# A change to a kernel

A Trainium2 kernel in Tile. Each change is traced through the code before it is run; then its result is given, and at the end why.

## The inputs

From the reference program:

~~~python
D_MODEL = 1024
BATCH = 1
SEQ = 128
DEPTH = 2
DEC_BATCH = 1
DEC_SEQ = 256
PAST_LEN = 128
GRID_W = 64
HEAD_DIM = 64
NA_HEADS = 4
NA_WIN_ROWS = 8
NA_WIN_COLS = 16
DIFF_HEADS = 4
DIFF_QK_DIM = 32
DIFF_V_DIM = 64
MLA_HEADS = 4
MLA_NOPE = 64
MLA_ROPE = 32
MLA_V = 64
MLA_KV_RANK = 128
SGU_GROUPS = 4
SGU_GROUP_DIM = 64
SGU_CHUNK = 128
D_FF = 4 * D_MODEL
ROPE_BASE = 10000.0
QBLOCK = 128
EPS = 1e-6
NEG_INF = -1e30
WIDTH_A = NA_HEADS * HEAD_DIM
WIDTH_B = DIFF_HEADS * DIFF_V_DIM
WIDTH_C = MLA_HEADS * MLA_V
WIDTH_D = SGU_GROUPS * SGU_GROUP_DIM
MIX_WIDTH = WIDTH_A + WIDTH_B + WIDTH_C + WIDTH_D
DIFF_QK_W = DIFF_HEADS * 2 * DIFF_QK_DIM
MLA_Q_W = MLA_HEADS * (MLA_NOPE + MLA_ROPE)
IN_SPLITS = (WIDTH_A, WIDTH_A, WIDTH_A, DIFF_QK_W, DIFF_QK_W, WIDTH_B,
             MLA_Q_W, MLA_KV_RANK, MLA_ROPE, WIDTH_D, WIDTH_D)
IN_COLS = 3 * WIDTH_A + 2 * DIFF_QK_W + WIDTH_B + MLA_Q_W + MLA_KV_RANK + MLA_ROPE + 2 * WIDTH_D
_first_inputs = setup_inputs
~~~

The reference program's inputs, by name, type and shape:

~~~text
x_prompt: float32 [1, 128, 1024]
x_sample: float32 [1, 256, 1024]
cache_na_k: float32 [1, 2, 4, 128, 64]
cache_na_v: float32 [1, 2, 4, 128, 64]
cache_diff_k: float32 [1, 2, 4, 128, 64]
cache_diff_v: float32 [1, 2, 4, 128, 64]
cache_mla_ckv: float32 [1, 2, 128, 128]
cache_mla_kpe: float32 [1, 2, 128, 32]
c: float32 [1, 1024]
c_ctx: float32 [1024]
w_ada: float32 [2, 1024, 6144]
b_ada: float32 [2, 6144]
g_mix: float32 [2, 1024]
g_ffn: float32 [2, 1024]
w_in: float32 [2, 1024, 2592]
w_out: float32 [2, 1024, 1024]
na_rpb: float32 [2, 4, 15, 31]
diff_lq1: float32 [2, 32]
diff_lk1: float32 [2, 32]
diff_lq2: float32 [2, 32]
diff_lk2: float32 [2, 32]
diff_g_subln: float32 [2, 64]
mla_g_ckv: float32 [2, 128]
mla_w_uk: float32 [2, 128, 256]
mla_w_uv: float32 [2, 128, 256]
sgu_g: float32 [2, 4, 64]
sgu_w: float32 [2, 4, 128, 128]
sgu_b: float32 [2, 4, 128]
w_ff1: float32 [2, 1024, 4096]
w_ff2: float32 [2, 4096, 1024]
g_final: float32 [1024]
~~~

## The kernel

This version passes the check below. Parts that the changes do not touch are left out, as marked.

~~~python
import math
from itertools import chain
from contextlib import ExitStack
import numpy as np
import concourse.bass as bass
import concourse.tile as tile
from concourse import mybir
from concourse.masks import make_identity
from concourse._compat import with_exitstack
F32 = mybir.dt.float32
F32R = mybir.dt.float32r
AF = mybir.ActivationFunctionType
ALU = mybir.AluOpType
AX = mybir.AxisListType
PSUM = bass.MemoryType.PSUM
P = 128
L = 2
D = 1024
KD = D // P
TP = 128
TS = 256
T = TP + TS
TX = T + 2
FF = 4096
KF = FF // P
EPS = 1e-6
LAG = 2
FILL_A = (2.9, 0.34)
FILL_B = (4.5, 0.34)
FILL_C = (2.5, 0.7)
GRID_W = 64
NBT = 13
NV1 = 512
NV2 = 416
SC_A = 64.0 ** -0.5
SC_B = 32.0 ** -0.5
SC_C = 96.0 ** -0.5
GELU_C = 2.0 * math.sqrt(2.0 / math.pi)
GELU_A = 0.044715
_SMALL = [
    ("lam", 128), ("sgu_b", 256), ("sgu_w", 512), ("na_v", 256), ("diff_v", 256),
    ("ckv", 128), ("kpe", 128), ("w_uk", 256), ("w_uv", 256),
]
SM = {}
_o = 0
for _n, _w in _SMALL:
    SM[_n] = (_o, _o + _w)
    _o += _w
SMW = _o
_VEC = [("m", 16)] + [
    (f"{n}{l}", w) for l in range(L)
    for n, w in (("b_ada", 48), ("g_mix", 8), ("g_ffn", 8), ("g_sub", 1), ("g_ckv", 1), ("sgu_g", 2))
] + [("g_final", 8)]
VC = {}
_o = 0
# ... lines 56 to 58 left out
VCW = _o
_GLOBAL = [
# ... lines 61 to 63 left out
GL = {}
# ... lines 65 to 68 left out
GLW = _o
@with_exitstack
def hybrid_step(ctx: ExitStack, tc: tile.TileContext, I, O):
    nc = tc.nc
    const = ctx.enter_context(tc.tile_pool(name="const", bufs=1))
    lay = ctx.enter_context(tc.tile_pool(name="lay", bufs=2))
    wp = ctx.enter_context(tc.tile_pool(name="wp", bufs=1))
    act = ctx.enter_context(tc.tile_pool(name="act", bufs=1))
    wk = ctx.enter_context(tc.tile_pool(name="wk", bufs=2))
    ps = ctx.enter_context(tc.tile_pool(name="ps", bufs=1, space=PSUM))
    uid = [0]
    def nm(s):
        uid[0] += 1
        return f"{s}_{uid[0]}"
    def sb(pool, shape, tag, bufs=None, dt=F32):
        return pool.tile(shape, dt, name=nm(tag), tag=tag, bufs=bufs)
    def pst(tag, bufs, shape=(P, 512)):
        return ps.tile(list(shape), F32, name=nm(tag), tag=tag, bufs=bufs)
    def ps_mm():
        return pst("mm", 2)
    def ps_ada():
        return pst("ada", 1)
    def ps_s():
        return pst("s", 2)
    def ps_t():
        return pst("t", 2)
    def ps_o():
        return pst("o", 1)
    PAIRS = 24
    def pair(shape=(P, 2, T), dt=F32):
        n = shape[1] * shape[2]
        t = act.tile([P, n], dt, name=nm("pair"), tag="pair", bufs=PAIRS, padded_shape=[P, 2 * TX])
        return t.rearrange("p (a b) -> p a b", a=shape[1])
    def hiloX():
        t = pair([P, 2, TX], F32R)
        return t[:, 0, :], t[:, 1, :]
    def hilo():
        t = pair(dt=F32R)
        return t[:, 0, :], t[:, 1, :]
    nc.scalar.preload_act_table_set("natural_log_exp_and_others")
    vec = const.tile([P, VCW], F32, name="vec")
    nc.sync.dma_start(vec, I["vec"])
    x = const.tile([P, KD, T], F32, name="x")
    nc.sync.dma_start(x[:, 0:2, :], I["x"][:, 0:2, :])
    gl = const.tile([P, GLW], F32, name="gl")
    def V(n):
        a, b = VC[n]
        return vec[:, a:b]
    def G(n):
        a, b = GL[n]
        return gl[:, a:b]
    ident = const.tile([P, P], F32, name="ident")
    make_identity(nc, ident)
    ones = const.tile([P, P], F32, name="ones")
    nc.vector.memset(ones, 1.0)
    ones64 = const.tile([P, P], F32, name="ones64")
# ... lines 125 to 127 left out
    eps_t = const.tile([P, 1], F32, name="eps_t")
    nc.vector.memset(eps_t, EPS)
    mT = V("m").rearrange("p (k v) -> p k v", v=2)
    sT = const.tile([P, KD, 32], F32, name="sT")
    nc.vector.memset(sT, 0.0)
    sig = const.tile([P, KD, 2], F32, name="sig")
    nc.vector.tensor_scalar_max(sig, mT, -80.0)
    nc.scalar.activation(sig, sig, AF.Exp, scale=-1.0)
# ... lines 136 to 140 left out
    def load_layer(l):
        t = sb(lay, [P, SMW], "small", 1)
        nc.sync.dma_start(t, I["small"][l])
        small_sb[l] = t
    def S(l, n):
        a, b = SM[n]
        return small_sb[l][:, a:b]
    def load_raw(src, n):
        raw = wp.tile([P, n], F32, name=nm("raw"), tag="raw", bufs=7, padded_shape=[P, 1024])
        nc.sync.dma_start(raw, src)
        return raw
    def load_split(src, n, pool=False):
        raw = load_raw(src, n)
        hi = wp.tile([P, n], F32R, name=nm("whi"), tag="whi", bufs=4, padded_shape=[P, 1024])
        lo = wp.tile([P, n], F32R, name=nm("wlo"), tag="wlo", bufs=4, padded_shape=[P, 1024])
        nc.scalar.copy(hi, raw)
        (nc.gpsimd if pool else nc.vector).tensor_sub(lo, raw, hi.bitcast(F32))
        return hi, lo
    def split(src, hi, lo):
        nc.scalar.copy(hi, src)
        nc.vector.tensor_sub(lo, src, hi.bitcast(F32))
    def mm3(out, l, r, start, stop):
        nc.tensor.matmul(out, lhsT=l[0], rhs=r[0], start=start, stop=False)
        nc.tensor.matmul(out, lhsT=l[0], rhs=r[1], start=False, stop=False)
        nc.tensor.matmul(out, lhsT=l[1], rhs=r[0], start=False, stop=stop)
    E = {}
    todo = []
    def fill(n=1):
        for _ in range(n):
            while todo:
                try:
                    next(todo[0])
                    break
                except StopIteration:
                    todo.pop(0)
    def ada_done(l, g):
        while (l, g) not in E:
            fill()
        return E[l, g]
    def ada(l, g):
        acc = ps_ada()
        for k in range(KD):
            raw = [load_raw(I["w_ada"][l, g, k, h], 1024) for h in range(2)]
            for j in range(4):
                nc.tensor.matmul(
                    acc[32 * j:32 * j + 32, :],
                    lhsT=sT[:, k, :],
                    rhs=raw[j // 2][:, (j % 2) * 512:(j % 2) * 512 + 512],
                    start=(k == 0), stop=(k == KD - 1),
                )
            yield
        e = sb(wk, [P, 512], "pc", 3)
        nc.scalar.copy(e, acc)
        tp = ps_t()
        for b in range(4):
            nc.tensor.transpose(tp[:, b * P:(b + 1) * P], e[:, b * P:(b + 1) * P], ident)
        eT = sb(lay, [P, 16, 2], f"eT{g}")
        bias = V(f"b_ada{l}")[:, 16 * g:16 * g + 16]
        nc.vector.tensor_tensor(
            eT.rearrange("p (j b) v -> p j b v", j=4),
            tp.rearrange("p (b j q) -> p j b q", b=4, j=4)[:, :, :, 0:2],
            bias.rearrange("p (j b o) -> p j b o", j=4, o=1).to_broadcast([P, 4, 4, 2]),
            ALU.add,
        )
        E[l, g] = eT
    def silu_rows():
        t = sb(act, [P, 2 * D], "kC", 1)
        nc.sync.dma_start(t, I["m_rows"])
        for c in range(0, 2 * D, 512):
            u = sb(wk, [P, 512], "pc", 3)
            nc.vector.tensor_scalar_max(u, t[:, c:c + 512], -40.0)
            nc.scalar.activation(u, u, AF.Exp, scale=-1.0)
            nc.scalar.activation(u, u, AF.Ln, bias=1.0)
            nc.scalar.activation(u, u, AF.Exp, scale=-1.0)
            nc.vector.tensor_mul(t[:, c:c + 512], t[:, c:c + 512], u)
        return t
# ... lines 217 to 230 left out
    def ada_quarter(q):
        acc = ps_ada()
        for c in range(4):
            raw = load_raw(I["w_ada0"][q, c], 1024)
            for i in range(2):
                k = 2 * c + i
                for j in range(4):
                    nc.tensor.matmul(
                        acc[32 * j:32 * j + 32, 0:P], lhsT=sT[:, k, :],
                        rhs=raw[:, i * 512 + j * P:i * 512 + (j + 1) * P],
                        start=(k == 0), stop=(k == KD - 1),
                    )
        e = sb(wk, [P, 512], "pc", 3)[:, 0:P]
        nc.scalar.copy(e, acc[:, 0:P])
        tp = ps_t()
        nc.tensor.transpose(tp[:, 0:P], e, ident)
        eT = sb(lay, [P, 2, 2, 2], "eTq", 4)
        bias = V("b_ada0")[:, 0:16].rearrange("p (s k o) -> p s k o", s=2, o=1)
        nc.vector.tensor_tensor(
            eT, tp[:, 0:P].rearrange("p (s k q) -> p s k q", s=2, k=2)[:, :, :, 0:2],
            bias[:, :, 2 * q:2 * q + 2, :].to_broadcast([P, 2, 2, 2]), ALU.add,
        )
        return eT
    def gain(scale, g):
        n = scale.shape[1]
        t = sb(lay, [P, KD, 2], "gain", 5)[:, 0:n, :]
        nc.vector.scalar_tensor_tensor(
            t, scale, 1.0, g.rearrange("p (k o) -> p k o", o=1).to_broadcast([P, n, 2]),
            ALU.add, ALU.mult,
        )
        return t
    def rsqrt(a, n, shape, tag, bufs=1):
        y = sb(wk, shape, tag, bufs)
        v = sb(wk, shape, tag + "v", 1)
        nc.scalar.activation(y, a, AF.Ln, scale=1.0 / n, bias=eps_t)
        nc.scalar.activation(y, y, AF.Exp, scale=-0.5)
        nc.vector.tensor_scalar(v, a, 1.0 / n, EPS, ALU.mult, ALU.add)
        nc.vector.tensor_mul(v, v, y)
        nc.vector.scalar_tensor_tensor(v, v, -0.5, y, ALU.mult, ALU.mult)
        nc.vector.scalar_tensor_tensor(y, v, 1.5, y, ALU.add, ALU.mult)
        return y
    def sq_add(acc, k):
        if k == 0:
            nc.scalar.activation(acc, x[:, 0, :], AF.Square)
            return
        s = sb(wk, [P, T], "h", 2)
        nc.scalar.activation(s, x[:, k, :], AF.Square)
        nc.vector.tensor_add(acc, acc, s)
    def x_rstd(acc):
        r = ps_t()
        nc.tensor.matmul(r[:, 0:T], lhsT=ones, rhs=acc, start=True, stop=True)
        return rsqrt(r[:, 0:T], float(D), [P, T], "xr", 2)
    def norm_h(k, rstd, gn, sh):
        h = sb(wk, [P, T], "h", 2)
        nc.gpsimd.tensor_mul(h, x[:, k, :], rstd)
        for v, (a, b) in enumerate(((0, TP), (TP, T))):
            nc.vector.tensor_scalar(
                h[:, a:b], h[:, a:b], gn[:, v:v + 1], sh[:, v:v + 1], ALU.mult, ALU.add
            )
        hi, lo = hilo()
        split(h, hi, lo)
        return hi, lo
    def gained(k, gn, sh):
        t = sb(wk, [P, TX], "rl", 2)
        for v, (a, b) in enumerate(((0, TP), (TP, T))):
            nc.vector.tensor_scalar_mul(t[:, a:b], x[:, k, a:b], gn[:, v:v + 1])
        nc.vector.tensor_copy(t[:, T:TX], sh)
        hi, lo = hiloX()
        split(t, hi, lo)
        return hi, lo
    def gelu(src, n):
        both = pair([P, 2, n])
        xs, t = both[:, 0, :], both[:, 1, :]
        nc.scalar.copy(xs, src)
        nc.scalar.activation(t, src, AF.Square)
        nc.vector.tensor_scalar(t, t, GELU_C * GELU_A, GELU_C, ALU.mult, ALU.add)
        nc.gpsimd.tensor_mul(t, t, xs)
        nc.vector.tensor_scalar_max(t, t, -40.0)
        nc.scalar.activation(t, t, AF.Exp, scale=-1.0)
        nc.scalar.activation(t, t, AF.Ln, bias=1.0)
        nc.scalar.activation(t, t, AF.Exp, scale=-1.0)
        return xs, t
    def rope(src, scale, out):
        raw = sb(wk, [P, TS], "rraw")
        nc.scalar.activation(raw, src, AF.Copy, scale=scale)
        rot = sb(wk, [P, TS], "rrot")
        nc.vector.stream_shuffle(rot, raw, [i ^ 8 for i in range(32)])
        nc.gpsimd.tensor_mul(raw, raw, G("cos"))
        nc.vector.tensor_mul(rot, rot, G("sin"))
        nc.vector.tensor_add(out, raw, rot)
    def proj_T(l, b, hs):
        w = load_split(I["w_inT"][l, b], 1024, b % 2)
        acc = ps_mm()
        for k in range(KD):
            mm3(acc[:, 0:T], [t[:, k * P:(k + 1) * P] for t in w], hs[k], k == 0, k == KD - 1)
            yield
        return acc
    def proj_V(l, part, hs):
        name, n, per = (("w_inV1", NV1, 2), ("w_inV2", NV2, 2))[part]
        acc = [ps_mm(), ps_mm(), ps_o()]
        for kk in range(KD // per):
            w = load_split(I[name][l, kk], per * n)
            for i in range(per):
                k = kk * per + i
                for t in range(3):
                    a = [q[:, t * P:(t + 1) * P] for q in hs[k]]
                    b = [q[:, i * n:(i + 1) * n] for q in w]
                    mm3(acc[t][:, 0:n], a, b, k == 0, k == KD - 1)
                    yield
        return acc
    def finish(g):
        while True:
            try:
                next(g)
            except StopIteration as e:
                return e.value
    def place(h):
        return 2 * (h % 2) + h // 2
    def soft_ctx(scores):
# ... lines 350 to 352 left out
        for i in range(2):
            s2 = ps_s()
            for j in range(2):
                scores(s2[:, j * P:(j + 1) * P], 2 * j + i)
# ... lines 357 to 368 left out
    def bc4(a):
        return a.rearrange("p (h o) -> p h o", o=1).to_broadcast([P, 4, TP])
    def soft_lat(s, nmx=None, scalar=None, p=None):
        if nmx is None:
            nmx = sb(wk, [P, 1], "nmx", 4)
            nc.vector.tensor_reduce(nmx, s, AX.X, ALU.max, negate=True)
        if p is None:
            p = sb(wk, [P, T], "pl", 4)
        sm = sb(wk, [P, 1], "sm", 4)
        nc.scalar.activation(p, s, AF.Exp, bias=nmx, accum_out=sm)
        nc.vector.reciprocal(sm, sm)
        if scalar is not None:
            nc.vector.tensor_mul(sm, sm, scalar)
        return p, sm
    def tr_ctx(p):
        tp = ps_t()
        for h in range(4):
            nc.tensor.transpose(tp[:, h * P:(h + 1) * P], p[:, h, :], ident)
        pT = sb(wk, [P, 4, TP], "pcT", 1)
        nc.scalar.copy(pT, tp.rearrange("p (h q) -> p h q", h=4))
        return pT
    def tr_lat(p, pT, qt):
        tp = ps_t()
        for c in range(3):
            nc.tensor.transpose(tp[:, c * P:(c + 1) * P], p[:, c * P:(c + 1) * P], ident)
        eng = nc.vector.tensor_copy if qt else nc.scalar.copy
        eng(pT[:, :, qt * P:(qt + 1) * P], tp[:, 0:T].rearrange("p (c q) -> p c q", c=3))
    def new_pT():
        return pair([P, 3, TS])
    def pv(acc, b, pTc, pTl, vc, vl):
        for i in range(2):
            nc.tensor.matmul(acc[64 * i:64 * i + 64, 0:TP], lhsT=vc(2 * b + i),
                             rhs=pTc[:, place(2 * b + i), :], start=True, stop=True)
        for c in range(3):
            for i in range(2):
                nc.tensor.matmul(acc[64 * i:64 * i + 64, TP:T], lhsT=vl(c, 2 * b + i),
                                 rhs=pTl[i][:, c, :], start=(c == 0), stop=(c == 2))
    def attend(ctx, lat, vc, vl, put, work, plan):
# ... lines 407 to 409 left out
        def between():
            n = step[0]
            step[0] += 1
            for _ in range(int((n + 1) * pieces) - int(n * pieces)):
                next(work, None)
            fill(int((n + 1) * ada_at) - int(n * ada_at))
        def ctx_steps():
            g = ctx
            while True:
                try:
                    next(g)
                except StopIteration as e:
                    return e.value
                between()
        pTc = ctx_steps()
        units = [(h, qt) for h in range(4) for qt in range(2)]
        done, pTs = {}, {}
        for n in range(len(units) + LAG + 1):
            if n < len(units):
                done[n] = lat(*units[n])
            between()
            if 0 <= n - LAG < len(units):
                h, qt = units[n - LAG]
                if qt == 0:
                    pTs[h] = new_pT()
                tr_lat(done.pop(n - LAG), pTs[h], qt)
            m = n - LAG - 1
            if m >= 0 and m % 4 == 3:
                b = m // 4
                o = ps_o()
                pv(o, b, pTc, [pTs[2 * b], pTs[2 * b + 1]], vc, vl)
                put(b, o)
        for _ in work:
            pass
    acc = sb(wk, [P, T], "acc", 1)
    for l in range(L):
        lam_init = 0.8 - 0.6 * math.exp(-0.3 * l)
        accs = [ps_mm(), ps_mm(), ps_s(), ps_s()]
        ws = []
        mod, hx = [], []
        for q in range(4):
            if l == 0:
                eq = ada_quarter(q)
                if q < 3:
                    nc.sync.dma_start(x[:, 2 * q + 2:2 * q + 4, :], I["x"][:, 2 * q + 2:2 * q + 4, :])
                gq = gain(eq[:, 1], V("g_mix0")[:, 2 * q:2 * q + 2])
                mod += [(gq[:, i, :], eq[:, 0, i, :]) for i in range(2)]
            elif q == 0:
                mod = [(g1[:, k, :], e0[:, k, :]) for k in range(KD)]
            if q == 0 and l == 0:
                ws = [load_split(I["w_inT"][l, b], 1024, b % 2) for b in range(4)]
            for k in (2 * q, 2 * q + 1):
                if l == 0:
                    hx.append(gained(k, *mod[k]))
                    sq_add(acc, k)
                else:
                    hx.append(hx1[k])
            for b in range(4 if l == 0 else 0):
                for k in (2 * q, 2 * q + 1):
                    mm3(accs[b][:, 0:TX], [t[:, k * P:(k + 1) * P] for t in ws[b]], hx[k], k == 0, k == KD - 1)
        for b in range(4 if l else 0):
            w = load_split(I["w_inT"][l, b], 1024, b % 2)
            for k in range(KD):
                mm3(accs[b][:, 0:TX], [t[:, k * P:(k + 1) * P] for t in w], hx[k], k == 0, k == KD - 1)
        rstd = x_rstd(acc)
        todo.append(ada(l, 1))
        todo.append(ada(l, 2))
        kfA = pair()
        nc.sync.dma_start(kfA[:, :, 0:TP], I["kc"][l, 0])
        qA = pair()
        kA = sb(act, [P, 2, TP], "kp", 1)
        for b in range(4):
            a = accs[b]
            sc = SC_A if b < 2 else 1.0
            sh = sb(wk, [P, 2], "rb", 2)
            nc.vector.tensor_scalar_mul(sh, a[:, T:TX], sc)
            t = sb(wk, [P, TX], "rl", 2)[:, 0:T]
            nc.vector.scalar_tensor_tensor(t, a[:, 0:T], sc, rstd, ALU.mult, ALU.mult)
            to = (qA[:, b, 0:TP], qA[:, b, TP:T]) if b < 2 else (kA[:, b - 2, :], kfA[:, b - 2, TP:T])
            for v, (c, d) in enumerate(((0, TP), (TP, T))):
                nc.scalar.activation(to[v], t[:, c:d], AF.Identity, bias=sh[:, v:v + 1])
        hs = [norm_h(k, rstd, *mod[k]) for k in range(KD)]
        nc.sync.dma_start(O["na_k"][l], kA)
        accs = finish(proj_V(l, 0, hs))
        if l == 0:
            load_layer(0)
            nc.sync.dma_start(gl, I["glob"])
        vA, vB = pair([P, 3, 256]), pair([P, 3, 256])
        for t in range(3):
            nc.scalar.copy(vA[:, t, :], accs[t][:, 0:256])
            nc.vector.tensor_copy(vB[:, t, :], accs[t][:, 256:512])
        nc.sync.dma_start(O["v"][l, 0], vA[:, 0, :])
        nc.sync.dma_start(O["v"][l, 1], vB[:, 0, :])
        bias = [pair() for _ in range(4)]
        for h in range(4):
            nc.gpsimd.memset(bias[h][:, :, 0:TP], 0.0)
            nc.sync.dma_start(bias[h][:, :, TP:T], I["bias"][l, h])
        oall = [None] * 8
        def put_o(k, src):
            hi, lo = hilo()
            split(src, hi, lo)
            oall[k] = (hi, lo)
        lt = sb(wk, [P, 2, 32], "lt", 1)
        lv = S(l, "lam").rearrange("p (a b d) -> p a b d", a=2, b=2)
        nc.vector.tensor_mul(lt, lv[:, :, 0, :], lv[:, :, 1, :])
        le = sb(wk, [P, 2], "le", 1)
        nc.vector.tensor_reduce(le, lt, AX.X, ALU.add)
        nc.scalar.activation(le, le, AF.Exp)
        nlam = sb(wk, [P, 1], "nlam", 2)
        nc.vector.scalar_tensor_tensor(
            nlam, le[:, 1:2], -lam_init, le[:, 0:1], ALU.add, ALU.subtract
        )
        kfB = pair()
        nc.sync.dma_start(kfB[:, :, 0:TP], I["kc"][l, 1])
        qB = pair()
        kB = sb(act, [P, 2, TP], "kp", 1)
        def proj_B():
            for b in range(2):
                a = yield from proj_T(l, 4 + b, hs)
                nc.scalar.activation(qB[:, b, 0:TP], a[:, 0:TP], AF.Copy, scale=SC_B)
                rope(a[:, TP:T], SC_B, qB[:, b, TP:T])
            for b in range(2):
                a = yield from proj_T(l, 6 + b, hs)
                nc.scalar.copy(kB[:, b, :], a[:, 0:TP])
                rope(a[:, TP:T], 1.0, kfB[:, b, TP:T])
            nc.sync.dma_start(O["diff_k"][l], kB)
        C = {}
        def tokens():
            ckvT = sb(act, [P, 512], "ckvT", 1)
            kC = C["k"] = sb(act, [96, 4, 512], "kC", 1)
            nc.vector.tensor_copy(ckvT[:, TP:2 * TP], S(l, "ckv"))
            nc.vector.tensor_copy(
                kC[64:96, :, TP:2 * TP],
                S(l, "kpe")[64:96, :].rearrange("p (o k) -> p o k", o=1).to_broadcast([32, 4, P]),
            )
            accs = yield from proj_V(l, 1, hs)
            vg = C["vg"] = pair([P, 3, 256])
            stage = []
            for t in range(3):
                a = accs[t]
                cs = sb(wk, [P, P], "cs", 3)
                ss1 = sb(wk, [P, 1], "ss1", 3)
                nc.scalar.activation(cs, a[:, 256:384], AF.Square, accum_out=ss1)
                rs = rsqrt(ss1, float(P), [P, 1], "cr", 3)
                nc.vector.tensor_scalar_mul(cs, a[:, 256:384], rs)
                k4 = sb(wk, [P, 96], "k4", 3)
                nc.gpsimd.memset(k4[:, 0:64], 0.0)
                kr = k4[:, 64:96]
                nc.vector.tensor_copy(kr, a[:, 384:416])
                if t == 0:
                    nc.sync.dma_start(O["kpe"][l], kr)
                else:
                    c = G("cost")[:, (t - 1) * 32:t * 32]
                    s = G("sint")[:, (t - 1) * 32:t * 32].rearrange("p (a b c) -> p a b c", a=2, b=2)
# ... lines 564 to 570 left out
                xs, sg = gelu(a[:, 0:256], 256)
                stage.append((cs, k4, xs, sg))
                yield
            for t in range(3):
                cs, k4, xs, sg = stage[t]
                at = (0, 256, 384)[t]
                tp = ps_t()
                nc.tensor.transpose(tp[:, 0:P], cs, ident)
                nc.tensor.transpose(tp[0:96, P:2 * P], k4, ident)
                nc.vector.tensor_scalar_mul(ckvT[:, at:at + P], tp[:, 0:P], V(f"g_ckv{l}"))
                nc.scalar.copy(
                    kC[64:96, :, at:at + P],
                    tp[64:96, P:2 * P].rearrange("p (o k) -> p o k", o=1).to_broadcast([32, 4, P]),
                )
                nc.vector.tensor_mul(xs, xs, sg)
                nc.gpsimd.tensor_mul(sg, xs, xs)
                s4_ = sb(wk, [P, 4], "gs4")
                nc.vector.tensor_reduce(s4_, sg.rearrange("p (g c) -> p g c", g=4), AX.X, ALU.add)
# ... lines 589 to 592 left out
                )
                yield
            nc.sync.dma_start(O["ckv"][l], ckvT[:, 0:P])
            vCp = C["vp"] = sb(act, [P, 256], "vCp", 1)
            vC = C["v"] = pair([P, 3, 256])
            for b in range(2):
                a = ps_mm()
                nc.tensor.matmul(a, lhsT=S(l, "w_uk")[:, b * P:(b + 1) * P], rhs=ckvT, start=True, stop=True)
                nc.scalar.copy(kC[0:64, 2 * b, :], a[0:64, :])
                nc.vector.tensor_copy(kC[0:64, 2 * b + 1, :], a[64:128, :])
                yield
            for c in range(2):
                a = ps_mm()
                for i in range(2):
                    nc.tensor.matmul(a[:, 256 * i:256 * i + 256],
                                     lhsT=ckvT[:, (2 * c + i) * P:(2 * c + i + 1) * P],
                                     rhs=S(l, "w_uv"), start=True, stop=True)
                if c == 0:
                    nc.vector.tensor_copy(vCp, a[:, 0:256])
                    nc.vector.tensor_copy(vC[:, 0, :], a[:, 256:512])
                else:
                    nc.vector.tensor_copy(vC[:, 1:3, :], a.rearrange("p (i n) -> p i n", i=2))
                yield
        def proj_C():
            qC = C["q"] = [pair() for _ in range(2)]
            a = yield from proj_T(l, 10, hs)
            for h in range(4):
                nc.scalar.activation(qC[h // 2][64:96, h % 2, 0:TP], a[32 * h:32 * h + 32, 0:TP], AF.Copy, scale=SC_C)
            qP = sb(wk, [P, TS], "rraw")
            rope(a[:, TP:T], SC_C, qP)
            for h in range(4):
                nc.vector.tensor_copy(qC[h // 2][64:96, h % 2, TP:T], qP[32 * h:32 * h + 32, :])
            for b in range(2):
                a = yield from proj_T(l, 8 + b, hs)
                nc.scalar.activation(qC[b][0:64, 0, :], a[0:64, 0:T], AF.Copy, scale=SC_C)
                nc.vector.tensor_scalar_mul(qC[b][0:64, 1, :], a[64:128, 0:T], SC_C)
        def group_D():
            for b in range(2):
                a = yield from proj_T(l, 11 + b, hs)
                us, sg = gelu(a[:, 0:T], T)
                yield
                nc.vector.tensor_mul(us, us, sg)
                o = ps_mm()
                for c in range(3):
                    for i in range(2):
                        g = 2 * b + i
                        nc.tensor.matmul(o[64 * i:64 * i + 64, c * P:(c + 1) * P],
                                         lhsT=C["vg"][:, c, 64 * g:64 * g + 64],
                                         rhs=S(l, "sgu_w")[:, g * P:(g + 1) * P], start=True, stop=True)
                m = sb(wk, [P, T], "h", 2)
                nc.vector.scalar_tensor_tensor(
                    m.rearrange("p (c q) -> p c q", c=3), o[:, 0:T].rearrange("p (c q) -> p c q", c=3),
                    V(f"sgu_g{l}")[:, b:b + 1],
                    S(l, "sgu_b")[:, b * P:(b + 1) * P].rearrange("p (o q) -> p o q", o=1).to_broadcast([P, 3, P]),
                    ALU.mult, ALU.add,
                )
                nc.vector.tensor_mul(m, m, us)
                put_o(6 + b, m)
                yield
        out_acc = sb(wk, [P, T], "acc", 1)
        hs2 = []
        M = {}
        def residual(acc_ps, m, gate):
            for v, (a, b) in enumerate(((0, TP), (TP, T))):
                nc.vector.scalar_tensor_tensor(
                    x[:, m, a:b], acc_ps[:, a:b], gate[:, m, v:v + 1], x[:, m, a:b], ALU.mult, ALU.add
                )
        def out_block(m):
            w = load_split(I["w_out"][l, m], 1024, m % 2)
            a = ps_mm()
            for k in (0, 1, 2, 3, 6, 7, 4, 5):
                mm3(a[:, 0:T], [t[:, k * P:(k + 1) * P] for t in w], oall[k], k == 0, k == 5)
                if k != 5:
                    yield
            residual(a, m, M["e1"][:, 0:8, :])
            hs2.append(gained(m, M["g2"][:, m, :], M["e1"][:, 8 + m, :]))
            sq_add(out_acc, m)
        outs = [out_block(m) for m in range(KD)]
        def ctx_A(out, h):
            r = slice(64 * (h % 2), 64 * (h % 2) + 64)
            nc.tensor.matmul(out, lhsT=qA[r, h // 2, 0:TP], rhs=kA[r, h // 2, :], start=True, stop=True)
        def ctx_1(scores):
            p, sm = soft_ctx(scores)
            yield
            nc.vector.tensor_mul(p, p, bc4(sm))
            yield
            return tr_ctx(p)
        def lat_A(h, qt):
            b, r = h // 2, slice(64 * (h % 2), 64 * (h % 2) + 64)
            s = ps_s()
            nc.tensor.matmul(s[:, 0:T], lhsT=qA[r, b, TP + qt * P:TP + (qt + 1) * P],
                             rhs=kfA[r, b, :], start=True, stop=True)
            p = sb(wk, [P, T], "pl", 4)
            mx = sb(wk, [P, 1], "nmx", 4)
# ... lines 687 to 703 left out
                def ctx_B(out, h):
                    r0 = 64 * (h % 2) + 32 * i
                    nc.tensor.matmul(out, lhsT=qB[r0:r0 + 32, h // 2, 0:TP], rhs=kB[r0:r0 + 32, h // 2, :],
                                     start=True, stop=True, tile_position=(r0, 0))
# ... lines 708 to 716 left out
        def lat_B(h, qt):
            b, pr = h // 2, []
            for j in range(2):
                r0 = 64 * (h % 2) + 32 * j
                s = ps_s()
                nc.tensor.matmul(s[:, 0:T], lhsT=qB[r0:r0 + 32, b, TP + qt * P:TP + (qt + 1) * P],
                                 rhs=kfB[r0:r0 + 32, b, :], start=True, stop=True, tile_position=(r0, 0))
                pr.append(soft_lat(s[:, 0:T], scalar=nlam if j else None))
            (p1, r1), (p2, r2) = pr
            nc.vector.tensor_scalar_mul(p2, p2, r2)
            nc.vector.scalar_tensor_tensor(p1, p1, r1, p2, ALU.mult, ALU.add)
            return p1
        oB = pair()
        def put_B(b, o):
            nc.scalar.copy(oB[:, b, :], o[:, 0:T])
            q = sb(wk, [P, T], "h", 2)
            nc.gpsimd.tensor_mul(q, oB[:, b, :], oB[:, b, :])
            r = ps_t()
            nc.tensor.matmul(r[:, 0:T], lhsT=ones64, rhs=q, start=True, stop=True)
            rs = rsqrt(r[:, 0:T], 64.0, [P, T], "xr", 2)
            gB = sb(wk, [P, 1], "gB")
            nc.vector.tensor_scalar_mul(gB, V(f"g_sub{l}"), 1.0 - lam_init)
            nc.vector.scalar_tensor_tensor(oB[:, b, :], oB[:, b, :], gB, rs, ALU.mult, ALU.mult)
            put_o(2 + b, oB[:, b, :])
# ... lines 741 to 746 left out
        def ctx_C(out, h):
            nc.tensor.matmul(out, lhsT=C["q"][h // 2][0:96, h % 2, 0:TP], rhs=C["k"][:, h, 0:TP],
                             start=True, stop=True)
        def lat_C(h, qt):
            qs = slice(TP + qt * P, TP + (qt + 1) * P)
            s = ps_s()
            nc.tensor.matmul(s[:, 0:T], lhsT=C["q"][h // 2][0:96, h % 2, qs], rhs=C["k"][:, h, TP:512],
                             start=True, stop=True)
            p, sm = soft_lat(s[:, 0:T])
            nc.vector.tensor_scalar_mul(p, p, sm)
            return p
        def early():
            for n in range(12):
                next(outs[n // 6])
                yield
        attend(
            ctx_1(ctx_C), lat_C, lambda h: C["vp"][:, 64 * h:64 * h + 64],
# ... lines 764 to 768 left out
        e2 = ada_done(l, 2)
        M["g2"] = gain(e2[:, 0:8, :], V(f"g_ffn{l}"))
        for g in outs:
            for _ in g:
                pass
        acc, hs = out_acc, hs2
        rstd = x_rstd(acc)
        acc = sb(wk, [P, T], "acc", 1)
        for half in range(2):
            hid = []
            for m in range(KF // 2):
                w = load_split(I["w_ff1"][l, half * (KF // 2) + m], 1024)
                a = ps_mm()
                for k in range(KD):
                    mm3(a[:, 0:TX], [t[:, k * P:(k + 1) * P] for t in w], hs[k], k == 0, k == KD - 1)
                r = sb(wk, [P, TX], "rl", 2)[:, 0:T]
                bias = sb(wk, [P, 2], "rb", 2)
                nc.vector.tensor_copy(bias, a[:, T:TX])
                nc.vector.tensor_mul(r, a[:, 0:T], rstd)
                for v, (c, d) in enumerate(((0, TP), (TP, T))):
                    nc.scalar.activation(r[:, c:d], r[:, c:d], AF.Relu, bias=bias[:, v:v + 1])
                hi, lo = hilo()
                nc.scalar.activation(hi, r, AF.Square)
                nc.gpsimd.tensor_mul(r, r, r)
                nc.vector.tensor_sub(lo, r, hi.bitcast(F32))
                hid.append((hi, lo))
                if l + 1 < L:
                    if half == 0 and m == 3:
                        rows = silu_rows()
                        junk = sb(lay, [P, SMW], "small", 1)
                        todo.append(ada_rows(rows, junk))
                    fill(m % 3 == 2)
            for m in range(KD):
                a = ps_mm()
                for q in range(2):
                    w = load_split(I["w_ff2"][l, half, m, q], 1024, q)
                    for i in range(8):
                        k = 8 * q + i
                        mm3(a[:, 0:T], [t[:, i * P:(i + 1) * P] for t in w], hid[k], k == 0, k == 15)
                residual(a, m, e2[:, 8:16, :])
                if half == 0:
                    fill()
                else:
                    if l + 1 < L:
                        if m == 0:
                            e0 = ada_done(1, 0)
                            load_layer(1)
                            g1 = gain(e0[:, 8:16, :], V(f"g_mix{l + 1}"))
                            hx1 = []
                        hx1.append(gained(m, g1[:, m, :], e0[:, m, :]))
                    if m < KD - 1 or l + 1 < L:
                        sq_add(acc, m)
    gf = V("g_final")
    last = sb(wk, [P, T], "h", 2)
    nc.scalar.activation(last, x[:, KD - 1, :], AF.Square)
    r = ps_t()
    nc.tensor.matmul(r[:, 0:T], lhsT=ones, rhs=acc, start=True, stop=False)
    nc.tensor.matmul(r[:, 0:T], lhsT=ones, rhs=last, start=False, stop=True)
    rstd = rsqrt(r[:, 0:T], float(D), [P, T], "xr", 2)
    for k in range(KD):
        y = pair([P, 1, T])[:, 0, :]
        if k % 3 == 2:
            nc.scalar.activation(y, x[:, k, :], AF.Copy, scale=gf[:, k:k + 1])
            nc.gpsimd.tensor_mul(y, y, rstd)
        else:
            nc.vector.scalar_tensor_tensor(y, x[:, k, :], gf[:, k:k + 1], rstd, ALU.mult, ALU.mult)
        (nc.sync if k % 2 else nc.scalar).dma_start(O["y"][k], y)
def _blocks(w, kt, mt):
    n = w.shape[0]
    return np.ascontiguousarray(
        w.reshape(n, kt, P, mt, P).transpose(0, 3, 2, 1, 4)
    ).reshape(n, mt, P, kt * P)
def _rope_tables():
    freqs = 10000.0 ** (-np.arange(8, dtype=np.float64) / 8)
    t = np.arange(TS)
    ang = np.concatenate(
        [(t // GRID_W)[:, None] * freqs] * 2 + [(t % GRID_W)[:, None] * freqs] * 2, axis=1
    )
    sign = np.where(np.arange(32) % 16 < 8, -1.0, 1.0)
    return np.cos(ang), np.sin(ang) * sign
def _na_index():
    q = np.arange(TS)
    r, c = q // GRID_W, q % GRID_W
    c0 = np.clip(c - 8, 0, GRID_W - 16)
    win = (c[None, :] >= c0[:, None]) & (c[None, :] < c0[:, None] + 16)
    dcol = np.clip(c[None, :] - c[:, None], -15, 15) + 15
    drow = r[None, :] - r[:, None] + 7
    return drow, dcol, win
def kernel(**inputs):
    import concourse.bacc as bacc
    from concourse.bass_utils import run_bass_kernel_spmd
    A = {k: np.asarray(v) for k, v in inputs.items()}
    f = np.float32
    in_ = {}
    xx = np.concatenate([A["x_prompt"][0], A["x_sample"][0]], axis=0)
    in_["x"] = np.ascontiguousarray(xx.T.reshape(KD, P, T).transpose(1, 0, 2))
    def feat(v):
        return v.reshape(-1, P).T
    cos, sin = _rope_tables()
    rep = lambda a: np.tile(a.T, (4, 1)).astype(f)
    glob = np.zeros((P, GLW), f)
    def put(d, arr, n, v):
        a, b = d[n]
        arr[:, a:b] = v.reshape(P, b - a)
    vec = np.zeros((P, VCW), f)
    m = np.stack([feat(A["c_ctx"]), feat(A["c"][0])], axis=2)
    put(VC, vec, "m", m)
    put(VC, vec, "g_final", feat(A["g_final"]))
    put(GL, glob, "cos", rep(cos))
    put(GL, glob, "sin", rep(sin))
    put(GL, glob, "cost", np.ascontiguousarray(cos.reshape(2, P, 32).transpose(1, 0, 2)).astype(f))
    put(GL, glob, "sint", np.ascontiguousarray(sin.reshape(2, P, 32).transpose(1, 0, 2)).astype(f))
    in_["glob"] = glob
    small = np.zeros((L, P, SMW), f)
    for l in range(L):
# ... lines 884 to 888 left out
        put(VC, vec, f"g_sub{l}", np.tile(A["diff_g_subln"][l], 2))
        put(VC, vec, f"g_ckv{l}", A["mla_g_ckv"][l])
        put(VC, vec, f"sgu_g{l}", feat(A["sgu_g"][l].reshape(-1)))
        lam = np.concatenate([A[n][l] for n in ("diff_lq1", "diff_lk1", "diff_lq2", "diff_lk2")])
        put(SM, s, "lam", np.broadcast_to(lam, (P, 128)))
        b = np.repeat(A["sgu_b"][l], 64, axis=0).reshape(2, P, P)
        put(SM, s, "sgu_b", np.ascontiguousarray(b.transpose(1, 0, 2)))
        put(SM, s, "sgu_w", np.ascontiguousarray(A["sgu_w"][l].transpose(2, 0, 1)))
        put(SM, s, "na_v", np.ascontiguousarray(A["cache_na_v"][0, l].transpose(1, 0, 2)))
        put(SM, s, "diff_v", np.ascontiguousarray(A["cache_diff_v"][0, l].transpose(1, 0, 2)))
        put(SM, s, "ckv", np.ascontiguousarray(A["cache_mla_ckv"][0, l].T))
        put(SM, s, "kpe", np.tile(A["cache_mla_kpe"][0, l].T, (4, 1)))
        put(SM, s, "w_uk", A["mla_w_uk"][l])
        put(SM, s, "w_uv", A["mla_w_uv"][l])
    in_["small"] = small
    in_["m_rows"] = np.ascontiguousarray(
        np.broadcast_to(np.concatenate([A["c_ctx"], A["c"][0]]), (P, 2 * D))
    )
    in_["w_adaT"] = np.ascontiguousarray(A["w_ada"][1, :, :2 * D].T).reshape(16, P, D)
    in_["vec"] = vec
    def heads_T(a):
        return a.transpose(0, 1, 3, 2).reshape(L, 2, P, TP).transpose(0, 2, 1, 3)
    in_["kc"] = np.ascontiguousarray(
        np.stack([heads_T(A["cache_na_k"][0]), heads_T(A["cache_diff_k"][0])], axis=1)
    )
    drow, dcol, win = _na_index()
    rpb = A["na_rpb"][:, :, drow, dcol]
    rpb = np.where(win, rpb, f(-1e30)).astype(f)
    in_["bias"] = np.ascontiguousarray(rpb.reshape(L, 4, 2, P, TS).transpose(0, 1, 3, 2, 4))
    w = A["w_ada"][0, :, :2 * D].reshape(4, 2, P, 2, 4, 256).transpose(4, 0, 2, 1, 3, 5)
    in_["w_ada0"] = np.ascontiguousarray(w).reshape(4, 4, P, 1024)
    w = A["w_ada"].reshape(L, KD, P, 3, 2, 1024)
    in_["w_ada"] = np.ascontiguousarray(w.transpose(0, 3, 1, 4, 2, 5))
    wi = A["w_in"]
    o = np.cumsum([0, 256, 256, 256, 256, 256, 256, 384, 128, 32, 256, 256])
    qc = np.arange(o[6], o[7]).reshape(4, 96)
    colsT = np.concatenate([
        np.arange(o[0], o[1]), np.arange(o[1], o[2]), np.arange(o[3], o[4]), np.arange(o[4], o[5]),
        qc[:, :64].reshape(-1), qc[:, 64:].reshape(-1), np.arange(o[9], o[10]),
    ])
    in_["w_inT"] = _blocks(wi[:, :, colsT], KD, NBT)
    def by_k(cols, per):
        v = wi[:, :, cols].reshape(L, KD // per, per, P, len(cols)).transpose(0, 1, 3, 2, 4)
        return np.ascontiguousarray(v).reshape(L, KD // per, P, per * len(cols))
    in_["w_inV1"] = by_k(np.concatenate([np.arange(o[2], o[3]), np.arange(o[5], o[6])]), 2)
    in_["w_inV2"] = by_k(
        np.concatenate([np.arange(o[10], o[11]), np.arange(o[7], o[8]), np.arange(o[8], o[9])]), 2
    )
    in_["w_out"] = _blocks(A["w_out"], KD, KD)
    in_["w_ff1"] = _blocks(A["w_ff1"], KD, KF)
    w2 = A["w_ff2"].reshape(L, 2, 2, 8, P, KD, P).transpose(0, 1, 5, 2, 4, 3, 6)
    in_["w_ff2"] = np.ascontiguousarray(w2).reshape(L, 2, KD, 2, P, 1024)
    outs = {
        "y": (KD, P, T), "na_k": (L, P, 2, TP), "v": (L, 2, TP, 256), "diff_k": (L, P, 2, TP),
        "ckv": (L, P, TP), "kpe": (L, TP, 32),
    }
    nc = bacc.Bacc("TRN2", target_bir_lowering=False, num_devices=1)
    I, O, arrays = {}, {}, {}
    for n, a in in_.items():
        arrays["in_" + n] = a
        I[n] = nc.dram_tensor("in_" + n, a.shape, mybir.dt.from_np(a.dtype), kind="ExternalInput").ap()
    for n, s in outs.items():
        O[n] = nc.dram_tensor("out_" + n, s, F32, kind="ExternalOutput").ap()
    with tile.TileContext(nc) as tc:
        hybrid_step(tc, I, O)
    res = run_bass_kernel_spmd(nc, [arrays], core_ids=[0]).results[0]
    R = {n: np.asarray(res["out_" + n]) for n in outs}
    y = R["y"].reshape(D, T).T
    c = np.ascontiguousarray
    def un_T(a):
        return c(a.transpose(0, 2, 1, 3).reshape(L, 4, 64, TP).transpose(0, 1, 3, 2))[None]
    def un_v(a):
        return c(a.reshape(L, TP, 4, 64).transpose(0, 2, 1, 3))[None]
    return (
        c(y[:TP])[None], c(y[TP:])[None],
        un_T(R["na_k"]), un_v(R["v"][:, 0]), un_T(R["diff_k"]), un_v(R["v"][:, 1]),
        c(R["ckv"].transpose(0, 2, 1))[None], c(R["kpe"])[None],
    )
~~~

## The check

Each version is built for the chip and then run in the instruction-level simulator with its race detector on. The run must end, and the outputs must be finite and agree with the reference within bounds. A version can fail by a data race, a semaphore race, a deadlock, NaN or inf, wrong values, a read of memory that it has not written, or a refusal by the build. The simulator fills memory that was never written with NaN and refuses most reads of bytes that still belong to an earlier tile. Tile gives a tile its slot at its first write; tiles of one tag take their slots in the order in which the code first writes them, while other ready work may be reordered; a deadlock over slots is found when the kernel is built.

## Change 1, to the kernel above

~~~diff
--- before.py
+++ after.py
@@ -25,7 +25,7 @@
 KF = FF // P
 EPS = 1e-6
 LAG = 2
-FILL_A = (2.9, 0.34)
+FILL_A = (1.5, 0.34)
 FILL_B = (4.5, 0.34)
 FILL_C = (2.5, 0.7)
 GRID_W = 64
@@ -310,9 +310,11 @@
         nc.scalar.activation(t, t, AF.Ln, bias=1.0)
         nc.scalar.activation(t, t, AF.Exp, scale=-1.0)
         return xs, t
-    def rope(src, scale, out):
+    def scaled(src, scale):
         raw = sb(wk, [P, TS], "rraw")
         nc.scalar.activation(raw, src, AF.Copy, scale=scale)
+        return raw
+    def rope(raw, out):
         rot = sb(wk, [P, TS], "rrot")
         nc.vector.stream_shuffle(rot, raw, [i ^ 8 for i in range(32)])
         nc.gpsimd.tensor_mul(raw, raw, G("cos"))
@@ -441,53 +443,58 @@
                 put(b, o)
         for _ in work:
             pass
+    ys = []
     acc = sb(wk, [P, T], "acc", 1)
     for l in range(L):
         lam_init = 0.8 - 0.6 * math.exp(-0.3 * l)
-        accs = [ps_mm(), ps_mm(), ps_s(), ps_s()]
-        ws = []
+        accs = [ps_mm(), ps_mm(), ps_s(), ps_s(), ps_o(), ps_t()]
         mod, hx = [], []
-        for q in range(4):
-            if l == 0:
+        if l == 0:
+            for q in range(4):
                 eq = ada_quarter(q)
+                gq = gain(eq[:, 1], V("g_mix0")[:, 2 * q:2 * q + 2])
+                mod += [(gq[:, i, :], eq[:, 0, i, :]) for i in range(2)]
+                ws = [load_split(I["w_inQ"][q, c], 768, c) for c in range(2)]
                 if q < 3:
                     nc.sync.dma_start(x[:, 2 * q + 2:2 * q + 4, :], I["x"][:, 2 * q + 2:2 * q + 4, :])
-                gq = gain(eq[:, 1], V("g_mix0")[:, 2 * q:2 * q + 2])
-                mod += [(gq[:, i, :], eq[:, 0, i, :]) for i in range(2)]
-            elif q == 0:
-                mod = [(g1[:, k, :], e0[:, k, :]) for k in range(KD)]
-            if q == 0 and l == 0:
-                ws = [load_split(I["w_inT"][l, b], 1024, b % 2) for b in range(4)]
-            for k in (2 * q, 2 * q + 1):
-                if l == 0:
-                    hx.append(gained(k, *mod[k]))
-                    sq_add(acc, k)
-                else:
-                    hx.append(hx1[k])
-            for b in range(4 if l == 0 else 0):
-                for k in (2 * q, 2 * q + 1):
-                    mm3(accs[b][:, 0:TX], [t[:, k * P:(k + 1) * P] for t in ws[b]], hx[k], k == 0, k == KD - 1)
-        for b in range(4 if l else 0):
-            w = load_split(I["w_inT"][l, b], 1024, b % 2)
-            for k in range(KD):
-                mm3(accs[b][:, 0:TX], [t[:, k * P:(k + 1) * P] for t in w], hx[k], k == 0, k == KD - 1)
+                for i in range(2):
+                    hx.append(gained(2 * q + i, *mod[2 * q + i]))
+                    sq_add(acc, 2 * q + i)
+                for b in range(6):
+                    for i in range(2):
+                        k, at = 2 * q + i, (2 * (b % 3) + i) * P
+                        mm3(accs[b][:, 0:TX], [t[:, at:at + P] for t in ws[b // 3]], hx[k], k == 0, k == KD - 1)
+        else:
+            mod = [(g1[:, k, :], e0[:, k, :]) for k in range(KD)]
+            hx = hx1
+            for b in range(6):
+                w = load_split(I["w_inT"][l, b], 1024, b % 2)
+                for k in range(KD):
+                    mm3(accs[b][:, 0:TX], [t[:, k * P:(k + 1) * P] for t in w], hx[k], k == 0, k == KD - 1)
         rstd = x_rstd(acc)
         todo.append(ada(l, 1))
         todo.append(ada(l, 2))
         kfA = pair()
         nc.sync.dma_start(kfA[:, :, 0:TP], I["kc"][l, 0])
-        qA = pair()
+        qA, qB = pair(), pair()
         kA = sb(act, [P, 2, TP], "kp", 1)
-        for b in range(4):
+        for b in range(6):
             a = accs[b]
-            sc = SC_A if b < 2 else 1.0
+            sc = (SC_A, 1.0, SC_B)[b // 2]
             sh = sb(wk, [P, 2], "rb", 2)
             nc.vector.tensor_scalar_mul(sh, a[:, T:TX], sc)
             t = sb(wk, [P, TX], "rl", 2)[:, 0:T]
             nc.vector.scalar_tensor_tensor(t, a[:, 0:T], sc, rstd, ALU.mult, ALU.mult)
-            to = (qA[:, b, 0:TP], qA[:, b, TP:T]) if b < 2 else (kA[:, b - 2, :], kfA[:, b - 2, TP:T])
+            if b < 2:
+                to = qA[:, b, 0:TP], qA[:, b, TP:T]
+            elif b < 4:
+                to = kA[:, b - 2, :], kfA[:, b - 2, TP:T]
+            else:
+                to = qB[:, b - 4, 0:TP], sb(wk, [P, TS], "rraw")
             for v, (c, d) in enumerate(((0, TP), (TP, T))):
                 nc.scalar.activation(to[v], t[:, c:d], AF.Identity, bias=sh[:, v:v + 1])
+            if b >= 4:
+                rope(to[1], qB[:, b - 4, TP:T])
         hs = [norm_h(k, rstd, *mod[k]) for k in range(KD)]
         nc.sync.dma_start(O["na_k"][l], kA)
         accs = finish(proj_V(l, 0, hs))
@@ -521,17 +528,12 @@
         )
         kfB = pair()
         nc.sync.dma_start(kfB[:, :, 0:TP], I["kc"][l, 1])
-        qB = pair()
         kB = sb(act, [P, 2, TP], "kp", 1)
         def proj_B():
             for b in range(2):
-                a = yield from proj_T(l, 4 + b, hs)
-                nc.scalar.activation(qB[:, b, 0:TP], a[:, 0:TP], AF.Copy, scale=SC_B)
-                rope(a[:, TP:T], SC_B, qB[:, b, TP:T])
-            for b in range(2):
                 a = yield from proj_T(l, 6 + b, hs)
                 nc.scalar.copy(kB[:, b, :], a[:, 0:TP])
-                rope(a[:, TP:T], 1.0, kfB[:, b, TP:T])
+                rope(scaled(a[:, TP:T], 1.0), kfB[:, b, TP:T])
             nc.sync.dma_start(O["diff_k"][l], kB)
         C = {}
         def tokens():
@@ -619,7 +621,7 @@
             for h in range(4):
                 nc.scalar.activation(qC[h // 2][64:96, h % 2, 0:TP], a[32 * h:32 * h + 32, 0:TP], AF.Copy, scale=SC_C)
             qP = sb(wk, [P, TS], "rraw")
-            rope(a[:, TP:T], SC_C, qP)
+            rope(scaled(a[:, TP:T], SC_C), qP)
             for h in range(4):
                 nc.vector.tensor_copy(qC[h // 2][64:96, h % 2, TP:T], qP[32 * h:32 * h + 32, :])
             for b in range(2):
@@ -818,6 +820,12 @@
                         hx1.append(gained(m, g1[:, m, :], e0[:, m, :]))
                     if m < KD - 1 or l + 1 < L:
                         sq_add(acc, m)
+                    if l + 1 == L and m < 3:
+                        if m % 2 == 0:
+                            ys.append(pair())
+                        nc.scalar.activation(
+                            ys[m // 2][:, m % 2, :], x[:, m, :], AF.Copy, scale=V("g_final")[:, m:m + 1]
+                        )
     gf = V("g_final")
     last = sb(wk, [P, T], "h", 2)
     nc.scalar.activation(last, x[:, KD - 1, :], AF.Square)
@@ -825,14 +833,18 @@
     nc.tensor.matmul(r[:, 0:T], lhsT=ones, rhs=acc, start=True, stop=False)
     nc.tensor.matmul(r[:, 0:T], lhsT=ones, rhs=last, start=False, stop=True)
     rstd = rsqrt(r[:, 0:T], float(D), [P, T], "xr", 2)
-    for k in range(KD):
-        y = pair([P, 1, T])[:, 0, :]
-        if k % 3 == 2:
-            nc.scalar.activation(y, x[:, k, :], AF.Copy, scale=gf[:, k:k + 1])
-            nc.gpsimd.tensor_mul(y, y, rstd)
-        else:
-            nc.vector.scalar_tensor_tensor(y, x[:, k, :], gf[:, k:k + 1], rstd, ALU.mult, ALU.mult)
-        (nc.sync if k % 2 else nc.scalar).dma_start(O["y"][k], y)
+    for n, ks in enumerate(((3, 4), (5, 6), (7,))):
+        y = pair()
+        for i, k in enumerate(ks):
+            nc.vector.scalar_tensor_tensor(y[:, i, :], x[:, k, :], gf[:, k:k + 1], rstd, ALU.mult, ALU.mult)
+        (nc.sync if n % 2 else nc.scalar).dma_start(
+            O["y"][:, ks[0]:ks[-1] + 1, :], y[:, 0:len(ks), :]
+        )
+    for n, ks in enumerate(((0, 1), (2,))):
+        y = ys[n]
+        for i, k in enumerate(ks):
+            nc.gpsimd.tensor_mul(y[:, i, :], y[:, i, :], rstd)
+        nc.sync.dma_start(O["y"][:, ks[0]:ks[-1] + 1, :], y[:, 0:len(ks), :])
 def _blocks(w, kt, mt):
     n = w.shape[0]
     return np.ascontiguousarray(
@@ -927,6 +939,8 @@
         qc[:, :64].reshape(-1), qc[:, 64:].reshape(-1), np.arange(o[9], o[10]),
     ])
     in_["w_inT"] = _blocks(wi[:, :, colsT], KD, NBT)
+    q = wi[0][:, colsT[:768]].reshape(4, 2, P, 2, 3, P).transpose(0, 3, 2, 4, 1, 5)
+    in_["w_inQ"] = np.ascontiguousarray(q).reshape(4, 2, P, 768)
     def by_k(cols, per):
         v = wi[:, :, cols].reshape(L, KD // per, per, P, len(cols)).transpose(0, 1, 3, 2, 4)
         return np.ascontiguousarray(v).reshape(L, KD // per, P, per * len(cols))
@@ -939,7 +953,7 @@
     w2 = A["w_ff2"].reshape(L, 2, 2, 8, P, KD, P).transpose(0, 1, 5, 2, 4, 3, 6)
     in_["w_ff2"] = np.ascontiguousarray(w2).reshape(L, 2, KD, 2, P, 1024)
     outs = {
-        "y": (KD, P, T), "na_k": (L, P, 2, TP), "v": (L, 2, TP, 256), "diff_k": (L, P, 2, TP),
+        "y": (P, KD, T), "na_k": (L, P, 2, TP), "v": (L, 2, TP, 256), "diff_k": (L, P, 2, TP),
         "ckv": (L, P, TP), "kpe": (L, TP, 32),
     }
     nc = bacc.Bacc("TRN2", target_bir_lowering=False, num_devices=1)
@@ -953,7 +967,7 @@
         hybrid_step(tc, I, O)
     res = run_bass_kernel_spmd(nc, [arrays], core_ids=[0]).results[0]
     R = {n: np.asarray(res["out_" + n]) for n in outs}
-    y = R["y"].reshape(D, T).T
+    y = R["y"].transpose(2, 1, 0).reshape(T, D)
     c = np.ascontiguousarray
     def un_T(a):
         return c(a.transpose(0, 2, 1, 3).reshape(L, 4, 64, TP).transpose(0, 1, 3, 2))[None]
~~~

### Trace

1. Hunks in order.
 - `FILL_A` goes from 2.9 to 1.5, pacing the work inside `attend`.
 - `rope` is split into `scaled(src, scale)` (tag `rraw`, ScalarE) and `rope(raw, out)` (tag `rrot`, `G("cos")`, `G("sin")`).
 - `accs` grows to six PSUM tiles, adding `ps_o()` and `ps_t()`. Layer 0 loads `I["w_inQ"][q, c]` with 768 columns, and layer 1 runs six blocks.
 - The consumer loop covers `range(6)`. `qB` is made early, and `b >= 4` uses `rraw` and `rope`.
 - `proj_B` loses its q half, and `proj_C` calls `rope(scaled(...))`.
 - The tail adds `ys` pairs and regroups the `y` stores. The host adds `w_inQ` and gives `y` the shape `(P, KD, T)`.

2. PSUM space. The tags are mm 2, ada 1, s 2, t 2 and o 1, so eight one-bank slots, unchanged. `accs` holds both mm, both s, the single o and one t. Can layer 0 block on tag t? The first-write order is tp of `ada_quarter(0)`, then `accs[5]` (b=5, q=0), then the tp of quarters 1, 2 and 3, then `r` in `x_rstd`. tp0 is released after the `tensor_tensor` into `eT`, and `accs[5]` keeps the other slot. Slots come from a free pool, so tp1, tp2, tp3 and `r` each take the slot freed before them. None of those needs `accs[5]` to be released, so there is no cycle. `ps_ada` is evacuated by `nc.scalar.copy(e, acc[:, 0:P])` each quarter.

3. Tag o: `accs[4]` is held until `nc.vector.scalar_tensor_tensor(t, a[:, 0:T], ...)` at b=4. The next o tile is the third accumulator of `proj_V`, written after that loop. The rstd path needs only t, so the loop can drain. In layer 1 the six blocks come before `x_rstd`, and `accs[5]` plus `r` fill the two t slots. This closes as well.

4. Accumulation groups. Each of the six accumulators has its own bank, `start` is k == 0 and `stop` is k == 7. Interleaving k across banks clears no other group's bits, because a first matmul clears only its own bank and quadrants. The width TX = 386 is below 512.

5. `w_inQ` layout. `wi[0][:, colsT[:768]]` has shape 1024 x 768, reshaped to (q 4, i 2, p 128, c 2, b3 3, n 128). The transpose (0,3,2,4,1,5) gives (q, c, p, b3, i, n), and the last three flatten to 768. The kernel takes `ws[b // 3]` at `(2 * (b % 3) + i) * P`. For b=4, i=1 that is c=1, column 3*128 = 384, which is b3=1, i=1 and matches. For b=5, i=1 it is 640..768, the end. The name `q` on the host is local and not read afterwards in the printed lines.

6. Weight slots. Each quarter makes two hi/lo splits against four slots, freed by that quarter's matmuls. `raw` has 7 slots; a quarter takes 4 for ada and 2 for the split. The x slices for q+1 are issued before `gained` of the next quarter reads them, and quarter 0 reads x[0:2], loaded at the top. Nothing is wrong here.

7. Pair slots in layer 0: `hx` 8, `kfA`, `qA`, `qB`, then `hs` 8 makes 19, and `vA`, `vB` make 21. The four `bias` tiles come after the `hx` matmuls have released theirs. `qB` was previously live through the same attention, so only its start moves. In layer 1, `hid` 16 plus `hx1` 8 is 24, and `kfA` waits for `hid`, whose last matmuls depend on no later pair.

8. The consumer loop by hand. At b=0, `sc` is SC_A and `to` is `qA`. At b=2, `sc` is 1.0 and `to` is `kA[:, 0]`, `kfA[:, 0]`. At b=4, `sc` is SC_B and `to` is `qB[:, 0, 0:TP]` plus a fresh `rraw` tile of TS = 256 columns. The two Identity activations write 128 and 256 columns. Then `rope(to[1], qB[:, 0, TP:T])` runs.
 - `stream_shuffle(rot, raw, ...)` reads written bytes.
 - `nc.gpsimd.tensor_mul(raw, raw, G("cos"))` reads `gl`. Who writes `gl` before this?

9. Search for the writer. `gl = const.tile([P, GLW], F32, name="gl")` near the top has no DMA beside it. The only printed write is `nc.sync.dma_start(gl, I["glob"])`, inside `if l == 0:` after `accs = finish(proj_V(l, 0, hs))`. The consumer loop stands before both `hs = [norm_h(...)]` and that `proj_V`, and the diff does not move the load. In the earlier version the first `rope` of layer 0 ran in `proj_B`, inside the attention, after the load. Now, at l=0, b=4, the multiply by `G("cos")` and the one by `G("sin")` are recorded before the write.

10. Could dependency tracking rescue this? Tile tracks accesses in code order, so a DMA recorded after the read becomes a write-after-read: the DMA must wait for the multiply. The order is therefore fixed the wrong way round, and no schedule lets the table arrive first. Lines 125 to 127 and 136 to 140 are left out. They sit among the `ones64` and `sT`/`sig` set-up, and nothing printed suggests a `gl` write there; a second load of the same table would make the later DMA pointless.

11. Remaining places. `proj_B` now covers only `proj_T(l, 6 + b)`, and `kfB` gets `scaled` output. `proj_C` keeps the order raw, then `qP`, on two `rraw` slots. In the tail, `ys[0]` and `ys[1]` take slots freed by `hs2` while `hid` holds 16. m=0,1 fill `ys[0]` and m=2 fills `ys[1][:, 0]`, after `residual` has updated x[m]. The k sets {3,4}, {5,6}, {7}, {0,1}, {2} cover 0..7 once. The host's `transpose(2, 1, 0).reshape(T, D)` on (P, KD, T) gives column k*128+p, as needed. GpSimd touches only SBUF operands.

12. Weighing. The PSUM, pair, layout and tail questions close. The layer 0 `rope` at b=4 reads `gl` before its only printed write, on every schedule. The forecast is a read of never-written memory, met at the first `G("cos")` access. NaN spreading into `qB` is the same bytes seen later, and a builder complaint over a tile read before its first write is the lesser alternative.

Verdict before the run: it reads memory that it has not written, or goes out of bounds (chance of passing: 3 in 100).

### Result

The version read memory that it had not written, or went out of bounds.

~~~text
RuntimeError: Attempt to read data for sbuf tensor gl_78 (id: 8) accessed memory that's uninitialized
~~~

## Trying a fix

Step 9 of the trace found this fault: the message's `gl_78` is the `gl` tile, which `rope` reads through `G("cos")` and `G("sin")` at l=0, b=4, before its only printed load. The repair records that load ahead of the six-block consumer loop.

~~~diff
--- before.py
+++ after.py
@@ -476,4 +476,6 @@
         todo.append(ada(l, 2))
         kfA = pair()
+        if l == 0:
+            nc.sync.dma_start(gl, I["glob"])
         nc.sync.dma_start(kfA[:, :, 0:TP], I["kc"][l, 0])
         qA, qB = pair(), pair()
@@ -501,5 +503,4 @@
         if l == 0:
             load_layer(0)
-            nc.sync.dma_start(gl, I["glob"])
         vA, vB = pair([P, 3, 256]), pair([P, 3, 256])
         for t in range(3):
~~~

The load of `gl` now precedes every printed `rope`, so both table multiplies wait for the DMA. It stays a single load into a `const` tile, so no slot count or space total changes. `cost` and `sint` come from the same load and are read later. The remaining risk is a second fault in the six-accumulator order, the early `qB`, or the `ys` tail, hidden until now; steps 2 to 8 and 11 count these as closed. Chance of passing: 90 in 100.

The patched version passed the check.

The pass confirms that loading `gl` ahead of the consumer loop removes the fault; the patched version was not run on a chip. It cures the fault: the multiplies now wait for the table's DMA, and nothing of the change is given up. The load could equally stand at any other place in the code between the creation of `gl` and the six-block consumer loop. The run tested the hunks together, none alone.

## Why change 1 failed

The deciding rule is Tile's: dependencies follow the tile access history in code order. A DMA recorded after the reads waits for them as a write after read, and one recorded before them makes them wait. Before the change, the late load was enough because every printed `rope` call came from `proj_B` or `proj_C`, both defined after it.

A chip would be harmed too (not run): the code orders the read before the load, so layer 0's latent columns of `qB` would be rotated by whatever bytes SBUF held.

The trace in hindsight. The forecast was right. Step 9 decided it by searching for the writer of `gl`; step 10 showed that recorded order makes the DMA wait for the reads. Step 10 leaned on left-out set-up lines holding no load of `gl`, which the message settles. Step 9's claim that the earlier first `rope` ran "inside the attention" rests on a left-out `attend` call, though the printed definition of `proj_B` already stands after the load. Step 12's "first `G("cos")` access" is not confirmed: the message names only the tensor, and `G("sin")` is read beside it. The patched version keeps the six accumulators, the `w_inQ` layout and the regrouped stores, so the doubts in steps 2 to 7 and 11 are settled for the simulator.

To carry over. When a computation is moved earlier in a Tile kernel, list every tile it reads, directly or through a helper such as `G(...)`, and check that the load or other write that fills the bytes it reads stands in the code before the new first read.
